# A change to a kernel

A Trainium2 kernel in raw Bass. Each change is traced through the code before it is run; then its result is given, and at the end why.

## The inputs

From the reference program:

~~~python
D_MODEL = 1024
BATCH = 1
SEQ = 512
DEPTH = 1
HEAD_DIM = 64
A_HEADS = 4
IDX_HEADS = 8
IDX_DIM = 32
DSA_TOPK_MAX = 256
B_HEADS = 4
B_KV_HEADS = 2
WINDOW = 128
C_HEADS = 4
MOBA_BLOCK = 256
MOBA_TOPK = 3
MOBA_Q_CHUNK = 64
D_HEADS = 4
Q_BLOCK = 128
N_BRANCH = 4
BRANCH_WIDTH = 4 * HEAD_DIM
PEER_HEADS = 8
N_KEYS = 128
N_EXPERTS = N_KEYS * N_KEYS
PEER_QDIM = 128
PEER_TOPK = 16
PEER_CHUNK = 128
LN_EPS = 1e-5
NEG_INF = -1e30
DEEPNORM_ALPHA = (2 * DEPTH) ** 0.25
DEEPNORM_BETA = (8 * DEPTH) ** -0.25
IN_WIDTHS = (
    A_HEADS * HEAD_DIM, HEAD_DIM, HEAD_DIM,
    IDX_HEADS * IDX_DIM, IDX_DIM, IDX_HEADS,
    B_HEADS * HEAD_DIM, B_KV_HEADS * HEAD_DIM, B_KV_HEADS * HEAD_DIM,
    C_HEADS * HEAD_DIM, C_HEADS * HEAD_DIM, C_HEADS * HEAD_DIM,
    D_HEADS * HEAD_DIM, D_HEADS * HEAD_DIM, D_HEADS * HEAD_DIM,
    N_BRANCH * D_MODEL,
)
IN_COLS = sum(IN_WIDTHS)
V_COLUMN_GROUPS = (2, 8, 11, 14)
kernel_name = 'hybrid_dsa_swa_moba_stickbreak_peer'
def setup_inputs(seed: int = 0) -> dict:
    key = jax.random.key(seed)
    ks = jax.random.split(key, 13)
    nrm = lambda k, shape: jax.random.normal(k, shape, jnp.float32)
    x = nrm(ks[0], (BATCH, SEQ, D_MODEL))
    bounds = np.concatenate([[0], np.cumsum(IN_WIDTHS)])
    col_scale = np.ones((IN_COLS,), np.float32)
    for gi in V_COLUMN_GROUPS:
        col_scale[bounds[gi]:bounds[gi + 1]] = DEEPNORM_BETA
    w_in = nrm(ks[1], (DEPTH, D_MODEL, IN_COLS)) * (D_MODEL ** -0.5) * jnp.asarray(col_scale)
    w_branch = nrm(ks[2], (DEPTH, N_BRANCH, BRANCH_WIDTH, D_MODEL)) * (BRANCH_WIDTH ** -0.5 * DEEPNORM_BETA)
    w_out = nrm(ks[3], (DEPTH, D_MODEL, D_MODEL)) * (D_MODEL ** -0.5 * DEEPNORM_BETA)
    attn_sinks = 0.5 * nrm(ks[4], (DEPTH, B_HEADS))
    ln1_g = 1.0 + 0.02 * nrm(ks[5], (DEPTH, D_MODEL))
    ln1_b = 0.02 * nrm(ks[6], (DEPTH, D_MODEL))
    peer_wq = nrm(ks[7], (DEPTH, D_MODEL, PEER_HEADS * PEER_QDIM)) * (D_MODEL ** -0.5)
    peer_subkeys = nrm(ks[8], (DEPTH, PEER_HEADS, 2, N_KEYS, PEER_QDIM // 2)) * ((PEER_QDIM // 2) ** -0.5)
    peer_u = nrm(ks[9], (DEPTH, N_EXPERTS, D_MODEL)) * (D_MODEL ** -0.5 * DEEPNORM_BETA)
    peer_v = nrm(ks[10], (DEPTH, N_EXPERTS, D_MODEL)) * ((PEER_HEADS * PEER_TOPK) ** -0.5 * DEEPNORM_BETA)
    ln2_g = 1.0 + 0.02 * nrm(ks[11], (DEPTH, D_MODEL))
    ln2_b = 0.02 * nrm(ks[12], (DEPTH, D_MODEL))
    return {'x': x, 'w_in': w_in, 'w_branch': w_branch, 'w_out': w_out, 'attn_sinks': attn_sinks,
            'ln1_g': ln1_g, 'ln1_b': ln1_b, 'peer_wq': peer_wq, 'peer_subkeys': peer_subkeys,
            'peer_u': peer_u, 'peer_v': peer_v, 'ln2_g': ln2_g, 'ln2_b': ln2_b}
def setup_inputs(seed=0):
    import zlib
    import numpy as np
    out = dict(_drawn_inputs(seed))
    spreads = {}
    factors = {'attn_sinks': 8.0,
     'ln1_g': 2.697,
     'ln1_b': 2.731,
     'peer_wq': 4.89,
     'peer_subkeys': 4.872,
     'peer_u': 5.183,
     'peer_v': 4.875,
     'ln2_g': 2.827,
     'ln2_b': 2.887}
    for name, (base, spread) in spreads.items():
        noise = np.random.default_rng([zlib.crc32(name.encode()), seed]).standard_normal(out[name].shape)
        drawn = base * np.exp(spread * noise) if base else spread * noise
        out[name] = jnp.asarray(drawn.astype(out[name].dtype))
    for name, factor in factors.items():
        out[name] = (out[name] * factor).astype(out[name].dtype)
    return out
~~~

## The kernel

This version passes the check below. Parts that the changes do not touch are left out, as marked.

~~~python
import concourse.bass as bass
from concourse import mybir
F32 = mybir.dt.float32
F32R = mybir.dt.float32r
U32 = mybir.dt.uint32
F16 = mybir.dt.float16
ALU = mybir.AluOpType
ACT = mybir.ActivationFunctionType
P = 128
S = 512
NT = S // P
DM = 1024
KC = DM // P
# ... lines 14 to 19 left out
EH, EK = 8, 16
NK = 128
# ... lines 22 to 32 left out
U_OUT = N_ATT + N_MERGE
U_WQ = U_OUT + KC
U_EXP = U_WQ + KC
U_VAL = U_EXP + P
U_END = U_VAL + P
RAW = 4
HI_AHEAD = 3
WARM = 16
LO_AHEAD = 2
TOK = 32
BANK_EXP = N_ATT + 16
DT = S - P
NB = DT // TOK
N_QUAD = DT // 4
MARKED = 8
N_MARK = DT // MARKED
# ... lines 49 to 61 stand in the diff
GATE_GROUP, GELU_GROUP = 16, 4
def dots_by(k):
    for (k0, n0), (k1, n1) in zip(DOT_PACE, DOT_PACE[1:]):
        if k < k1:
# ... lines 66 to 74 stand in the diff
SET = {"C": 0, "B": 0, "D": 6, "A": 6}
SLOPE = {"A": SLOPES[0::3], "B": SLOPES[1::3], "C": SLOPES[2::3]}
V_CHUNK = {"A": 0, "C": 1, "D": 3, "B": 5}
# ... lines 78 to 82 left out
V_UNITS = {2: (9, 0), 7: (4, 1), 8: (5, 2), 13: (10, 3), 14: (11, 4), 20: (4, 5)}
# ... lines 84 to 109 left out
def peer_block(nc, xT, x_rows, w_units, u_units, v_rows, u_rows, sinks, ln1_g, ln1_b, subk, ln2_g, ln2_b,
               gelu_d, gate_d, out):
    base = 16512
    def at(name, kb, shape, dt=F32):
        return nc.alloc_sbuf_tensor_at(name, shape, dt, offset=base + int(kb * 1024))
# ... lines 115 to 119 left out
    R = 80
# ... lines 121 to 138 left out
    iota = at("iota", R + 124, [P, P])
    small = at("small", R + 124.5, [P, 160])
    numbers = at("numbers", R + 125.25, [P, P, 2], F16)
# ... lines 142 to 171 left out
    sub = at("sub", R + 36, [P, NT, 2 * EH * NK])
    cand = at("cand", R + 0, [P, EH, 10, 8])
    s_top = at("s_top", R + 35, [P, EH, 2, EK])
    i_top = at("i_top", R + 9, [P, EH, 2, EK], U32)
    c_top = at("c_top", R + 10, [P, EH, EK])
# ... lines 177 to 190 stand in the diff
    g_own = at("g_own", R + 122, [P, P])
    h_own = at("h_own", R + 122.5, [P, P])
    w_own = at("w_own", R + 123, [P, P])
    u_got = [at(f"u_got{i}", R + kb, [P, DM]) for i, kb in enumerate((36, 40, 116, 44, 48))]
# ... lines 195 to 197 left out
    gelu_in = [at(f"gelu_in{i}", R + 56 + 6 * i, [P, GELU_GROUP, DT]) for i in range(2)]
    gh_hi = at("gh_hi", R + 24, [P, 4, DT], F32R)
    gh_lo = at("gh_lo", R + 30, [P, 4, DT], F32R)
    gh = at("gh", R + 52, [P, 2, DT])
# ... lines 202 to 207 stand in the diff
        "const_in", "kidx_in", "xtok_in", "ln_in", "sk_in", "ln2_in", "out_done"))
    x_in = [sem(f"x_in{i}") for i in range(4)]
    raw_in = [sem(f"raw_in{i}") for i in range(RAW)]
    hi_done, lo_done, unit_done, bank_read = (sem(n) for n in ("hi_done", "lo_done", "unit_done", "bank_read"))
    x_hi, x_lo, consts, const_step, dve_step = (sem(n) for n in (
        "x_hi", "x_lo", "consts", "const_step", "dve_step"))
    score_full, relu_done, idx_added = (sem(n) for n in ("score_full", "relu_done", "idx_added"))
    item_scores, item_read, t_full, t_read_act, t_read_dve, vt_full, vt_read = (sem(n) for n in (
        "item_scores", "item_read", "t_full", "t_read_act", "t_read_dve", "vt_full", "vt_read"))
    nbias_set, exp_done, sink_exp, probs_set = (sem(n) for n in ("nbias_set", "exp_done", "sink_exp", "probs_set"))
    masked_set, abs_set, stick_exp, stick_ln, softplus_set, keep_hi_set, keep_lo_set, signs_set, weight_exp = (sem(n) for n in (
        "masked_set", "abs_set", "stick_exp", "stick_ln", "softplus_set", "keep_hi_set", "keep_lo_set", "signs_set", "weight_exp"))
    pv_done, y_set = sem("pv_done"), sem("y_set")
    y_hi_set, y_lo_set, sig_kept, branch_full, prod_set, merge_step, m_hi_set, m_set = (sem(n) for n in (
        "y_hi_set", "y_lo_set", "sig_kept", "branch_full", "prod_set", "merge_step", "m_hi_set", "m_set"))
    mix_full, norm1_set = sem("mix_full"), sem("norm1_set")
    ffn_full, norm2_set, scaled2_set, last_set = (sem(n) for n in ("ffn_full", "norm2_set", "scaled2_set", "last_set"))
    var_set, std_set, h_set, hT_full, hT_hi, hT_lo = (sem(n) for n in (
        "var_set", "std_set", "h_set", "hT_full", "hT_hi", "hT_lo"))
    sk_zero, sk_hi_set, sk_lo_set, q_hi_set, q_lo_set, sub_full, sub_set = (sem(n) for n in (
        "sk_zero", "sk_hi_set", "sk_lo_set", "q_hi_set", "q_lo_set", "sub_full", "sub_set"))
    lo_pool, lo_dve = sem("lo_pool"), sem("lo_dve")
# ... lines 230 to 237 stand in the diff
    u_in = [sem(f"u_in{i}") for i in range(U_SLOTS)]
    v_in = [sem(f"v_in{i}") for i in range(V_SLOTS)]
    gate_back = [sem(f"gate_back{i}") for i in range(2)]
    gelu_back = [sem(f"gelu_back{i}") for i in range(2)]
    gh_set, gh_hi_set, gh_lo_set, var2_set, std2_set, out_set, shift_set, last_full, last_times_g = (sem(n) for n in (
        "gh_set", "gh_hi_set", "gh_lo_set", "var2_set", "std2_set", "out_set", "shift_set", "last_full", "last_times_g"))
    def wait_lo(engine, n):
        if n < U_EXP + LO_AHEAD:
            engine.wait_ge(lo_done, n + 1)
        else:
            first = U_EXP + LO_AHEAD
            if n < first + P:
                engine.wait_ge(lo_pool, n - first + 1)
            else:
                engine.wait_ge(lo_dve, n - first - P + 1)
# ... lines 253 to 264 left out
    with nc.Block() as block:
        @block.sync
        def _(sp):
# ... lines 268 to 276 left out
            sp.dma_start(sink_t, sinks.to_broadcast([P, NH])).then_inc(const_in, 16)
# ... lines 278 to 285 left out
            sp.dma_start(ln_g[:], ln1_g.to_broadcast([P, DM])).then_inc(ln_in, 16)
            sp.dma_start(ln_b[:], ln1_b.to_broadcast([P, DM])).then_inc(ln_in, 16)
# ... lines 288 to 293 left out
            def load_gates(g, part):
                if g >= 2:
                    sp.wait_ge(gh_set, GATE_GROUP * (g - 1))
                slot = g % 2
                if g == 0:
                    half = GATE_GROUP // 2
# ... lines 300 to 306 stand in the diff
                                 gate_d[3 * part:3 * part + 3, :, first:first + GATE_GROUP, :]
                                 .rearrange("b p j t -> p b j t")).then_inc(gate_back[slot], 16)
            def load_gelu(m):
# ... lines 310 to 312 left out
                first = GELU_GROUP * m - KEPT
                sp.dma_start(gelu_in[m % 2][:], gelu_d[:, first:first + GELU_GROUP, :])\
                    .then_inc(gelu_back[m % 2], 16)
            for j in range(P):
                load_unit(U_EXP + j, u_units[j])
                if j == P - 5:
                    sp.wait_ge(gate_read, N_QUAD)
# ... lines 320 to 329 stand in the diff
                    sp.dma_start(ln2_bt[:], ln2_b.to_broadcast([P, DM])).then_inc(ln2_in, 16)
                if j % GELU_GROUP == 0 and j >= 8 and j // GELU_GROUP < P // GELU_GROUP:
                    load_gelu(j // GELU_GROUP)
                at_group = (j + 10) % GATE_GROUP
# ... lines 334 to 339 left out
            for a in range(2):
                cols = slice(S * a, S * a + S)
                sp.wait_ge(last_set, a + 1)
                sp.dma_start(out[(NT - 1) * P:NT * P, cols], x_tok[:, NT - 1, cols]).then_inc(out_done, 16)
            sp.wait_ge(out_done, 16 * (NT + 1))
        @block.gpsimd
        def _(pool):
# ... lines 347 to 354 left out
            def split_lo(n, in_loop=0):
                pool.wait_ge(hi_done, in_loop + n + 1)
                pool.tensor_tensor(lo_of(n), raw[:, n % RAW, :], hi_of(n).bitcast(F32),
                                   ALU.subtract).then_inc(lo_done, 1)
# ... lines 359 to 380 left out
            pool.iota(iota[:], pattern=[[1, P]], base=0, channel_multiplier=0, **exact).then_inc(consts, 1)
            pool.iota(numbers[:], pattern=[[1, P], [0, 2]], base=0, channel_multiplier=0, **exact)\
                .then_inc(numbers_set, 1)
# ... lines 384 to 392 left out
            def expert_lo(k):
                n = U_EXP + k + LO_AHEAD
                pool.wait_ge(hi_done, n + 1)
# ... lines 396 to 408 stand in the diff
                pool.indirect_dma_start(
                    out=v_got[e % V_SLOTS][:], out_offset=None, in_=v_rows.rearrange("p a d -> (p a) d"),
                    in_offset=bass.IndirectOffsetOnAxis(ap=eid[:, e:e + 1], axis=0)).then_inc(v_in[e % V_SLOTS], 16)
            got = [0]
            def rows_to(n):
                while got[0] < min(n, P):
                    get_u(got[0])
                    got[0] += 1
# ... lines 417 to 426 stand in the diff
            for e in range(P):
                get_v(e)
            pool.wait_ge(ln2_in, 32)
            for t in range(NT - 1):
# ... lines 431 to 434 left out
        def _(act):
            def split_hi(n):
                act.wait_ge(raw_in[n % RAW], 16 * (n // RAW + 1))
                if U_WQ <= n < U_WQ + RAW:
                    act.wait_ge(prod_set, 4 * KC)
                elif U_WQ + RAW <= n < U_EXP:
                    act.wait_ge(unit_done, n - 2 * RAW + 1)
                elif n >= RAW:
                    act.wait_ge(unit_done, n - RAW + 1)
                act.activation(hi_of(n), raw[:, n % RAW, :], ACT.Copy).then_inc(hi_done, 1)
# ... lines 445 to 449 left out
            def v_to_tokens(n):
                act.wait_ge(vt_full, V_ORDER.index(n) + 1)
                act.activation(v_tok[:, V_UNITS[n][1]], ps[:, n % 2, :].rearrange("p (t c) -> p t c", t=NT),
                               ACT.Copy).then_inc(vt_read, 1)
# ... lines 454 to 602 left out
            def gelu_of(j):
                act.wait_ge(unit_done, U_EXP + j + 1)
                kept = j - (P - KEPT)
                if kept >= 0:
                    to = gelu_in[kept // GELU_GROUP][:, kept % GELU_GROUP, :]
                    act.activation(to, ps[:, j % 2, 0:DT], ACT.Gelu).then_inc(bank_read, 1)
                else:
                    if j >= 2:
                        act.wait_ge(gelu_out[j % 2], 16 * (j // 2))
                    act.activation(gelu_t[:, j % 2, :], ps[:, j % 2, 0:DT], ACT.Gelu).then_inc(bank_read, 1)
                    act.wait_ge(bank_read, BANK_EXP + j + 1)
                    act.dma_start(gelu_d[:, j, :], gelu_t[:, j % 2, :]).then_inc(gelu_out[j % 2], 16)
            def expert_unit(j):
                split_hi(U_EXP + j + HI_AHEAD)
                gelu_of(j)
            def take_gates(q):
                body, quad = q // 8, q % 8
                act.wait_ge(gate_full, q + 1)
                if quad == 0 and body >= 2:
                    act.wait_ge(stage_out[body % 2], 16 * (body // 2))
                act.activation(stage[body % 2][:, :, 4 * quad:4 * quad + 4],
                               ps[:, 2 + q % 3, :].rearrange("p (t j) -> p j t", t=4), ACT.Copy,
                               scale=1.0 / GATE_SCALE).then_inc(gate_read, 1)
                if quad == 7:
                    store_gates(body)
            def store_gates(body):
                act.wait_ge(gate_read, 8 * body + 8)
                act.dma_start(gate_d[body].rearrange("p j t -> p (j t)"),
                              stage[body % 2][:].rearrange("p j t -> p (j t)")).then_inc(stage_out[body % 2], 16)
            def gate_exp(b):
                act.wait_ge(gexp_in, b + 1)
                act.activation(pick[:, 2, :], pick[:, 2, :], ACT.Exp).then_inc(gexp_done, 1)
            for k in range(FIRST_UNITS):
                expert_unit(k)
                if k == FIRST_UNITS - 4:
                    gate_exp(0)
# ... lines 639 to 656 stand in the diff
                act.activation(x_tok[:, t, :], x_tok[:, t, :], ACT.Identity, scale=rstd[:, t:t + 1],
                               bias=newton[:, t:t + 1]).then_inc(norm2_set, 1)
            def gh_high(j):
                act.wait_ge(gh_set, j + 1)
                if j >= 4:
                    act.wait_ge(unit_done, U_VAL + j - 3)
                act.activation(gh_hi[:, j % 4, :], gh[:, j % 2, :], ACT.Copy).then_inc(gh_hi_set, 1)
# ... lines 664 to 670 stand in the diff
            act.wait_ge(dot_done, P)
            act.activation(h_own[:], h_own[:], ACT.Gelu).then_inc(own_gelu, 1)
            for j in range(P):
                if U_VAL + j + HI_AHEAD < U_END:
# ... lines 675 to 683 left out
        def _(dve):
# ... lines 685 to 689 left out
            for c in range(0, KC, 2):
                dve.wait_ge(x_hi, c // 2 + 1)
                dve.tensor_tensor(tok_lo[:, c:c + 2, :], x_raw[:, c:c + 2, :], tok_hi[:, c:c + 2, :].bitcast(F32),
                                  ALU.subtract).then_inc(x_lo, 1)
# ... lines 694 to 698 left out
            for s in range(3 * IH):
# ... lines 700 to 706 left out
                else:
                    ins = dve.scalar_tensor_tensor(acc, tmp[:, s % 2, :n], w, acc, ALU.mult, ALU.add)
# ... lines 709 to 721 left out
            def scores(s):
# ... lines 723 to 751 left out
                else:
                    first, last = slice(0, i * P), slice(i * P, n)
# ... lines 754 to 896 left out
            def hT_low(t):
                dve.wait_ge(hT_hi, t + 1)
                dve.tensor_tensor(tok_lo[:, :, t * P:(t + 1) * P],
                                  ps[:, 2 * t:2 * t + 2, :].rearrange("p a (c q) -> p (a c) q", c=4),
                                  tok_hi[:, :, t * P:(t + 1) * P].bitcast(F32), ALU.subtract).then_inc(hT_lo, 1)
# ... lines 902 to 919 left out
            def settled(ins):
                n_step[0] += 1
                ins.then_inc(route_step, 1)
                dve.wait_ge(route_step, n_step[0])
            def value_lo(k):
                n = U_VAL + k + LO_AHEAD
                dve.wait_ge(hi_done, n + 1)
# ... lines 927 to 935 stand in the diff
                if e < 2:
                    dve.tensor_scalar(own[e][:], v_got[e % V_SLOTS][:], w_own[:, e:e + 1], None, ALU.mult)\
                        .then_inc(fma_done, 1)
                else:
# ... lines 940 to 946 stand in the diff
                for h, p in halves:
                    if (h, p) == (EH // 2, 0):
                        between()
# ... lines 950 to 999 left out
                settled(ins)
                dve.tensor_tensor(pick[:, 2, :].rearrange("p (h k) -> p h k", h=EH), c_top[:],
                                  c_top[:, :, 0:1].to_broadcast([P, EH, EK]), ALU.subtract).then_inc(gexp_in, 1)
# ... lines 1003 to 1011 stand in the diff
                settled(dve.tensor_scalar(c_eight[:], pos, 7, 8, ALU.bitwise_and, ALU.bitwise_or))
                dve.scalar_tensor_tensor(c_last[:], c_line[:], 9.0, c_eight[:], ALU.is_equal, ALU.mult)
                dve.scalar_tensor_tensor(c_second[:], c_line[:], 1.0, c_eight[:], ALU.is_equal, ALU.mult)
                settled(dve.scalar_tensor_tensor(c_other[:], c_line[:], 9.0, c_low[:], ALU.is_lt, ALU.mult))
                dve.scalar_tensor_tensor(c_row[:], c_line[:], -1.0, c_last[:], ALU.add, ALU.max)
# ... lines 1017 to 1034 stand in the diff
                dve.wait_ge(gexp_done, b + 1)
                g = pick[:, 2, :].rearrange("p (h k) -> p h k", h=EH)
                settled(dve.tensor_reduce(g_sum[:, 0, :], g, mybir.AxisListType.X, ALU.add))
                settled(dve.reciprocal(g_sum[:, 1, :], g_sum[:, 0, :]))
                to = g_own if b == 0 else pick[:, 2, :]
                dve.tensor_tensor(to[:].rearrange("p (h k) -> p h k", h=EH), g,
                                  g_sum[:, 1, :].unsqueeze(2).to_broadcast([P, EH, EK]), ALU.mult)\
# ... lines 1042 to 1077 stand in the diff
                    dve.wait_ge(gelu_back[m % 2], 16 * (m // 2))
                dve.tensor_tensor(gh[:, j % 2, :].rearrange("p (b t) -> p b t", b=NB),
                                  gate_in[g % 2][:, :, j % GATE_GROUP, :],
                                  gelu_in[m % 2][:, j % GELU_GROUP, :].rearrange("p (b t) -> p b t", b=NB), ALU.mult)\
                    .then_inc(gh_set, 1)
            def gh_low(j):
                dve.wait_ge(gh_hi_set, j + 1)
                dve.tensor_tensor(gh_lo[:, j % 4, :], gh[:, j % 2, :], gh_hi[:, j % 4, :].bitcast(F32),
                                  ALU.subtract).then_inc(gh_lo_set, 1)
# ... lines 1087 to 1107 left out
            def dots_to(n):
                while dots[0] < min(n, P):
                    dot(dots[0])
                    dots[0] += 1
# ... lines 1112 to 1116 left out
                    fma(fmas[0])
                    fmas[0] += 1
            dve.wait_ge(q_lo_set, EH)
# ... lines 1120 to 1144 stand in the diff
                        for i in range(2):
                            dve.wait_ge(gelu_out[i], 16 * (P - KEPT) // 2)
                    times_gelu(j - (P - 3))
# ... lines 1148 to 1167 left out
        def _(pe):
# ... lines 1169 to 1172 left out
            def project(n, bank):
# ... lines 1174 to 1177 left out
                for c in range(KC):
                    cols = slice(c * P, (c + 1) * P)
                    last = three(to, w_hi[:, s, cols], w_lo[:, s, cols], tok_hi[:, c, tokens], tok_lo[:, c, tokens],
# ... lines 1181 to 1190 left out
            def v_to_tokens(n):
                pe.wait_ge(bank_read, n + 1)
                for t in range(NT):
                    last = pe.transpose(ps[:, n % 2, t * P:(t + 1) * P], projT[:, V_UNITS[n][0], t * P:(t + 1) * P],
# ... lines 1195 to 1232 left out
            def weights(s):
# ... lines 1234 to 1236 left out
                if kind == "D":
# ... lines 1238 to 1240 left out
                    for kt in range(i + 1):
                        to = ps[:, 4 + kt // 2, 2 * P * (kt % 2):2 * P * (kt % 2) + 2 * P].rearrange("p (b q) -> p b q", b=2)
                        for k2 in range(kt, i + 1):
                            signs, keys = (after_r if k2 == kt else ones_r)[:], slice(k2 * P, (k2 + 1) * P)
                            pe.matmul(to, signs, keep_hi[s % 2][:, :, keys], start=k2 == kt, stop=False)
                            last = pe.matmul(to, signs, keep_lo[s % 2][:, :, keys], start=False, stop=k2 == i)
                else:
                    pe.wait_ge(probs_set, 2 * (soft_item(s) + 1))
                    for ab in range(2):
                        for j in range(keys_of(kind, i)[1] // P):
                            block_ = slice(j * P, (j + 1) * P)
                            last = pe.transpose(ps[:, 4 + ab, block_], row[s % 2][:, ab, block_], ident[:])
# ... lines 1253 to 1347 left out
            def fill_to(count):
                while filled[0] < count:
# ... lines 1350 to 1355 left out
                    last = three(ps[:, n % 2, :], w_hi[:, n % RAW, cols], w_lo[:, n % RAW, cols],
# ... lines 1357 to 1391 left out
            def add_tile(n, t, l_hi, l_lo, start, stop, column):
# ... lines 1393 to 1398 left out
                for o, wh, wl in h:
                    last = pe.matmul(o, l_lo[:, tile_], wh, start=False, stop=stop)
                return last
            def last_halves(first, t, operands, column):
                tile_ = slice(column * P, (column + 1) * P)
                for a in range(2):
                    o, cols = ps[:, 2 * t + a, :], slice(a * S, a * S + S)
                    for k in range(RAW):
                        s, (l_hi, l_lo) = (first + k) % RAW, operands(k)
                        last = three(o, l_hi[:, tile_], l_lo[:, tile_], w_hi[:, s, cols], w_lo[:, s, cols],
                                     False, k == RAW - 1)
                    last.then_inc(last_full, 1)
            def last_units(first, tiles, ready, operands, full, between, before=0):
                for t in tiles:
                    for k in range(RAW):
# ... lines 1414 to 1417 left out
                        last = add_tile(n, t, *operands(k), False, k == RAW - 1, t - before)
# ... lines 1419 to 1423 left out
            def transpose_h(t):
                pe.wait_ge(h_set, t + 1)
                for c in range(KC):
                    last = pe.transpose(ps[:, 2 * t + c // 4, (c % 4) * P:(c % 4 + 1) * P],
                                        x_tok[:, t, c * P:(c + 1) * P], ident[:])
                last.then_inc(hT_full, 1)
            def project_half(n, bank, half):
# ... lines 1431 to 1433 left out
                for c in range(KC):
                    cols = slice(c * P, (c + 1) * P)
                    last = three(ps[:, bank, tokens], hi_of(n)[:, cols], lo_of(n)[:, cols],
# ... lines 1437 to 1440 left out
            for c in range(RAW):
                pe.wait_ge(lo_done, U_OUT + c + 1)
                pe.wait_ge(m_set, c + 1)
                for t in ((0, 3, 1, 2) if c == 0 else range(NT)):
# ... lines 1445 to 1448 left out
                    last = add_tile(U_OUT + c, t, m_hi[:, c, :], m_lo[:, c, :], c == 0, False, t)
# ... lines 1450 to 1458 left out
            pe.wait_ge(hT_lo, NT)
# ... lines 1460 to 1467 left out
            for f in range(16):
# ... lines 1469 to 1471 left out
                for a in range(2):
                    h = 2 * (f % 4) + a
                    tile_ = slice(t * P, (t + 1) * P)
                    last = three(ps[:, 2 + f % 4, 2 * NK * a:2 * NK * a + 2 * NK], q_hi[:, h, tile_], q_lo[:, h, tile_],
                                 sk_hi[:, h, :], sk_lo[:, h, :], True, True)
                last.then_inc(sub_full, 1)
            def expert_unit(j):
                if j >= 2:
                    pe.wait_ge(bank_read, BANK_EXP + j - 1)
                project(U_EXP + j, j % 2)
            def turn_picks(b):
                pe.wait_ge(pick_set, b + 1)
                for k in range(3):
# ... lines 1485 to 1512 stand in the diff
                n = U_VAL + j
                wait_lo(pe, n)
                pe.wait_ge(gh_lo_set, j + 1)
                for t in range(1, NT):
                    last = add_tile(n, t, gh_hi[:, j % 4, :], gh_lo[:, j % 4, :], j == 0, False, t - 1)
                last.then_inc(unit_done, 1)
            pe.wait_ge(gate_read, N_QUAD)
            for j in range(P - RAW):
                value_unit(j)
            last_units(U_END - RAW, range(1, NT - 1), lambda k: pe.wait_ge(gh_lo_set, P - RAW + k + 1),
# ... lines 1523 to 1526 left out
def kernel(x, w_in, w_branch, w_out, attn_sinks, ln1_g, ln1_b, peer_wq, peer_subkeys,
# ... lines 1528 to 1541 left out
    gate = [w["g"][:, (g % 4) * DM + (g // 4) * P:(g % 4) * DM + (g // 4) * P + P] for g in range(32)]
# ... lines 1543 to 1581 left out
~~~

## The check

Each version is built for the chip and then run in the instruction-level simulator with its race detector on. The run must end, and the outputs must be finite and agree with the reference within bounds. A version can fail by a data race, a semaphore race, a deadlock, NaN or inf, wrong values, a read of memory that it has not written, or a refusal by the build. The simulator fills memory that was never written with NaN and refuses most reads of bytes that still belong to an earlier tile.

## Change 1, to the kernel above

~~~diff
--- before.py
+++ after.py
@@ -49,13 +49,11 @@
 PIECES = 2
 GATE_SCALE = 2.0 ** 15
 FIRST_UNITS = 16
-STEPS = 15
-ROUTE_AT = {1: FIRST_UNITS, 2: 57, 3: 89}
-MARK_AT = {1: 30, 2: 62, 3: 94}
-MARK_UNITS = {1: 27, 2: 27, 3: 22}
-TAIL = MARK_AT[3] + MARK_UNITS[3]
-DOT_PACE = ((FIRST_UNITS + 6, 0), (MARK_AT[1], 3), (ROUTE_AT[2], 33), (MARK_AT[2], 35), (ROUTE_AT[3], 65),
-            (MARK_AT[3], 67), (TAIL, 109), (P - 2, P))
+STEPS = 22
+MARK_AT = {1: 33, 2: 64, 3: 95, 4: 115}
+TAIL = MARK_AT[4]
+DOT_PACE = ((FIRST_UNITS + 5, 0), (MARK_AT[1], 11), (MARK_AT[2], 45), (MARK_AT[3], 79), (TAIL, 110), (P - 3, P))
+EARLY, EARLY_SLOTS = 10, 3
 U_SLOTS, V_SLOTS = 5, 6
 FMA_START, FMA_END = 2, P - 12
 KEPT = 8
@@ -66,9 +64,18 @@
             return n0 + (n1 - n0) * max(0, k + 1 - k0) // (k1 - k0)
     return P
 def groups_by(b, k):
-    return P // MARKED * (b - 1) + P // MARKED * k // MARK_UNITS[b]
-def groups_in(b, k):
-    return range(groups_by(b, k), groups_by(b, k + 1))
+    return P // MARKED * (b - 1) + P // MARKED * k // (MARK_AT[b + 1] - MARK_AT[b])
+def groups_in(j):
+    b = marking_at(j)
+    return range(groups_by(b, j - MARK_AT[b]), groups_by(b, j - MARK_AT[b] + 1)) if b else range(0)
+def marking_at(j):
+    return sum(j >= MARK_AT[b] for b in range(1, NT)) if j < TAIL else 0
+def row_slot(e):
+    return e % EARLY_SLOTS if e < EARLY else (e - EARLY) % U_SLOTS
+def slot_uses(e):
+    return sum(row_slot(i) == row_slot(e) for i in range(e))
+def slot_free(e):
+    return max((i + 1 for i in range(e) if row_slot(i) == row_slot(e)), default=0)
 HEADS = [("C", h) for h in range(NH)] + [("D", h) for h in range(NH)] + \
         [("B", h) for h in (0, 2, 1, 3)] + [("A", h) for h in range(NH)]
 Y_SLOT = {"A": 0, "B": 2, "C": 4, "D": 6}
@@ -177,14 +184,15 @@
     c_pos = at("c_pos", R + 10.5, [P, EH, EK], U32)
     c_row = at("c_row", R + 11, [P, EH * EK])
     c_col = at("c_col", R + 11.5, [P, EH * EK])
-    c_line, c_low, c_eight = (at(f"c_part{i}", R + 4 + 0.5 * i, [P, EH * EK], U32) for i in range(3))
-    c_last, c_second, c_other = (at(f"c_part{i}", R + 4 + 0.5 * i, [P, EH * EK]) for i in range(3, 6))
+    c_line, c_low, c_eight = (at(f"c_part{i}", R + 6.5 + 0.5 * i, [P, EH * EK], U32) for i in range(3))
+    c_last, c_second, c_other = (at(f"c_part{i + 3}", R + kb, [P, EH * EK]) for i, kb in enumerate((8, 8.5, 13.5)))
     pick = at("pick", R + 12, [P, 3, P])
-    marks = at("marks", R + 14.5, [P, 4, P], F16)
+    mark_keys = at("mark_keys", R + 14.5, [P, P // 2, 2, 2], F16)
+    mark_gates = at("mark_gates", R + 15, [P, P // 2, 2, 2], F16)
+    low_gates = at("low_gates", R + 14, [P, P])
     g_sum = at("g_sum", R + 15.5, [P, 2, EH])
-    match = at("match", R + 28, [P, 2, MARKED // 2, P, 2], F16)
-    left = at("left", R + 16, [P, 3, MARKED // 2, P, 2], F16)
-    right = [at(f"right{i}", R + kb, [P, 3, MARKED // 2, P, 2], F16) for i, kb in enumerate((22, 2.5))]
+    hits = at("hits", R + 16, [P, 3, MARKED // 2, 2, P, 2], F16)
+    right = [at(f"right{i}", R + kb, [P, MARKED // 2, PIECES, P, 2], F16) for i, kb in enumerate((28, 2.5))]
     gelu_t = at("gelu_t", R + 32, [P, 2, DT])
     stage = [at(f"stage{i}", R + 84 + 16 * i, [P, P, TOK]) for i in range(2)]
     eid = at("eid", R + 121.5, [P, P], U32)
@@ -202,6 +210,8 @@
     ln2_gt = at("ln2_gt", 72, [P, DM])
     ln2_bt = at("ln2_bt", 76, [P, DM])
     ps = nc.alloc_psum_tensor("ps", [P, 8, S], F32)
+    ranks = ps[:, 5, DT:DT + EK]
+    top_keys = [ps[:, 5, P * p:P * p + EH * EK].rearrange("p (h c) -> p h c", h=EH) for p in range(2)]
     def sem(name):
         return nc.alloc_semaphore(name)
     const_in, kidx_in, xtok_in, ln_in, sk_in, ln2_in, out_done = (sem(n) for n in (
@@ -230,8 +240,8 @@
     gelu_out = [sem(f"gelu_out{i}") for i in range(2)]
     route_step, gexp_in, gexp_done, pick_set, pickT_full, pickT_set = (sem(n) for n in (
         "route_step", "gexp_in", "gexp_done", "pick_set", "pickT_full", "pickT_set"))
-    match_set, right_set, gate_full, gate_read, marks_step, numbers_set = (sem(n) for n in (
-        "match_set", "right_set", "gate_full", "gate_read", "marks_step", "numbers_set"))
+    match_set, right_set, low_set, first_gates, gate_full, gate_read, marks_step, numbers_set = (sem(n) for n in (
+        "match_set", "right_set", "low_set", "first_gates", "gate_full", "gate_read", "marks_step", "numbers_set"))
     stage_out = [sem(f"stage_out{i}") for i in range(2)]
     eid_set, dot_done, own_gelu, fma_done, own_x = (sem(n) for n in (
         "eid_set", "dot_done", "own_gelu", "fma_done", "own_x"))
@@ -300,7 +310,7 @@
                     first = (P - KEPT, 0)[part]
                     sp.dma_start(gate_in[slot][:, :, half * part:half * part + half, :],
                                  gate_d[:, :, first:first + half, :].rearrange("b p j t -> p b j t"))\
-                        .then_inc(gate_back[slot], 16)
+                        .then_inc(gate_back[slot] if part else first_gates, 16)
                 else:
                     first = GATE_GROUP * g - KEPT
                     sp.dma_start(gate_in[slot][:, 3 * part:3 * part + 3, :, :],
@@ -320,10 +330,10 @@
                     for s in range(2):
                         sp.wait_ge(stage_out[s], 16 * (NB // 2))
                     load_gates(0, 0)
-                if j == P - 4:
-                    load_gates(0, 1)
             for j in range(P):
                 load_unit(U_VAL + j, v_rows[:, (j - KEPT) % P, :])
+                if j == 2:
+                    load_gates(0, 1)
                 if j == 5:
                     sp.wait_ge(unit_done, U_VAL)
                     sp.dma_start(ln2_gt[:], ln2_g.to_broadcast([P, DM])).then_inc(ln2_in, 16)
@@ -396,13 +406,13 @@
                 pool.tensor_tensor(w_lo[:, n % RAW, :], raw[:, n % RAW, :], w_hi[:, n % RAW, :].bitcast(F32),
                                    ALU.subtract).then_inc(lo_pool, 1)
             def get_u(e):
-                if e >= U_SLOTS:
-                    pool.wait_ge(dot_done, e - U_SLOTS + 1)
-                elif e == 3:
+                if e == EARLY + EARLY_SLOTS:
                     pool.wait_ge(pick_set, 2)
+                if slot_free(e):
+                    pool.wait_ge(dot_done, slot_free(e))
                 pool.indirect_dma_start(
-                    out=u_got[e % U_SLOTS][:], out_offset=None, in_=u_rows,
-                    in_offset=bass.IndirectOffsetOnAxis(ap=eid[:, e:e + 1], axis=0)).then_inc(u_in[e % U_SLOTS], 16)
+                    out=u_got[row_slot(e)][:], out_offset=None, in_=u_rows,
+                    in_offset=bass.IndirectOffsetOnAxis(ap=eid[:, e:e + 1], axis=0)).then_inc(u_in[row_slot(e)], 16)
             def get_v(e):
                 if e >= V_SLOTS:
                     pool.wait_ge(fma_done, e - V_SLOTS + 1)
@@ -417,10 +427,12 @@
             for k in range(FIRST_UNITS):
                 expert_lo(k)
             pool.wait_ge(eid_set, 1)
-            rows_to(3)
+            rows_to(EARLY_SLOTS)
             for k in range(FIRST_UNITS, P):
+                rows_to(min(EARLY, dots_by(k - 1) + EARLY_SLOTS) if k < MARK_AT[1] + 1 else dots_by(k - 1) + U_SLOTS)
+                if marking_at(k):
+                    pool.wait_ge(right_set, max(1, groups_by(marking_at(k), k - MARK_AT[marking_at(k)] + 1)))
                 expert_lo(k)
-                rows_to(dots_by(k - 1) + U_SLOTS if k >= MARK_AT[1] else 3)
             rows_to(P)
             for s in range(2):
                 pool.wait_ge(stage_out[s], 16 * (NB // 2))
@@ -639,18 +651,25 @@
             def take_group(m):
                 take_gates(2 * m)
                 take_gates(2 * m + 1)
-            for b in range(1, NT):
-                for j in range(ROUTE_AT[b], MARK_AT[b]):
-                    expert_unit(j)
-                    if j == ROUTE_AT[b] and b > 1:
-                        for m in groups_in(b - 1, MARK_UNITS[b - 1] - 1):
-                            take_group(m)
-                    if j == (MARK_AT[b] - 3 if b == 1 else ROUTE_AT[b] + 1):
-                        gate_exp(b)
-                for k in range(MARK_UNITS[b]):
-                    for m in groups_in(b, k - 1) if k > 0 else ():
-                        take_group(m)
-                    expert_unit(MARK_AT[b] + k)
+            def low_products(m):
+                act.wait_ge(match_set, m + 1)
+                if m >= 2:
+                    act.wait_ge(gate_full, 2 * (m - 1))
+                for t in range(MARKED):
+                    tok = MARKED * (m % (P // MARKED)) + t
+                    ins = act.activation(right[m % 2][:, t // 2, 1, :, t % 2], hits[:, m % 3, t // 2, 1, :, t % 2],
+                                         ACT.Copy, scale=low_gates[:, tok:tok + 1])
+                ins.then_inc(low_set, 1)
+            for j in range(FIRST_UNITS, TAIL):
+                for m in groups_in(j - 1):
+                    take_group(m)
+                split_hi(U_EXP + j + HI_AHEAD)
+                for m in groups_in(j):
+                    if m < 2 * P // MARKED:
+                        low_products(m)
+                gelu_of(j)
+                if j + 6 in (MARK_AT[1] + 3, MARK_AT[2], MARK_AT[3]):
+                    gate_exp(marking_at(j) + 1)
             def finish_norm(t):
                 root(t, var2_set, std2_set)
                 act.wait_ge(shift_set, t + 1)
@@ -664,7 +683,7 @@
             for j in range(TAIL, P):
                 expert_unit(j)
                 if j == TAIL:
-                    for m in groups_in(3, MARK_UNITS[3] - 1):
+                    for m in groups_in(TAIL - 1):
                         take_group(m)
                 if j >= P - 3:
                     gh_high(j - (P - 3))
@@ -927,9 +946,9 @@
                 dve.tensor_tensor(w_lo[:, n % RAW, :], raw[:, n % RAW, :], w_hi[:, n % RAW, :].bitcast(F32),
                                   ALU.subtract).then_inc(lo_dve, 1)
             def dot(e):
-                dve.wait_ge(u_in[e % U_SLOTS], 16 * (e // U_SLOTS + 1))
+                dve.wait_ge(u_in[row_slot(e)], 16 * (slot_uses(e) + 1))
                 dve.tensor_tensor_reduce(
-                    out=u_got[e % U_SLOTS][:], in0=u_got[e % U_SLOTS][:], in1=ps[:, 6:8, :].rearrange("p a n -> p (a n)"), scale=1.0, scalar=0.0,
+                    out=u_got[row_slot(e)][:], in0=u_got[row_slot(e)][:], in1=ps[:, 6:8, :].rearrange("p a n -> p (a n)"), scale=1.0, scalar=0.0,
                     op0=ALU.mult, op1=ALU.add, accum_out=h_own[:, e:e + 1]).then_inc(dot_done, 1)
             def fma(e):
                 dve.wait_ge(v_in[e % V_SLOTS], 16 * (e // V_SLOTS + 1))
@@ -940,7 +959,7 @@
                     dve.wait_ge(fma_done, e - 1)
                     dve.scalar_tensor_tensor(own[e % 2][:], v_got[e % V_SLOTS][:], w_own[:, e:e + 1], own[e % 2][:],
                                              ALU.mult, ALU.add).then_inc(fma_done, 1)
-            def route(b, between=lambda: None, marks_end=lambda: None, dots_here=lambda: None):
+            def route(b, between=lambda: None):
                 halves = [(h, p) for h in range(EH) for p in range(2)]
                 work = sub[:, b, :].rearrange("p (h s k) -> p h s k", h=EH, s=2)
                 dve.wait_ge(sub_set, 4 * b + 4)
@@ -1003,9 +1022,7 @@
                 for h in range(EH):
                     ins = dve.max_index(c_pos[:, h, 8:16], c_top[:, h, 8:16], rows[:, h, :])
                 settled(ins)
-                marks_end()
-                if b > 1:
-                    dve.wait_ge(gate_full, 32 * (b - 1))
+                between()
                 pos = c_pos[:].rearrange("p h k -> p (h k)")
                 dve.tensor_scalar(c_line[:], pos, 3, None, ALU.logical_shift_right)
                 dve.tensor_scalar(c_low[:], pos, 7, None, ALU.bitwise_and)
@@ -1017,18 +1034,21 @@
                 settled(dve.tensor_tensor(c_col[:], c_second[:], c_other[:], ALU.max))
                 if b == 0:
                     dve.wait_ge(sub_set, 16)
-                elif b > 1:
-                    dve.wait_ge(gate_read, 32 * (b - 1))
-                hot = ps[:, 2:6, :].rearrange("p a (k c) -> p (a k) c", c=EK)
+                    dve.tensor_copy(ranks, iota[:, 0:EK])
+                for p in range(2):
+                    ins = dve.tensor_copy(top_keys[p], i_top[:, :, p, :])
+                settled(ins)
+                hot = sub[:, b, :].rearrange("p (k c) -> p k c", c=EK)
                 for p, rank in ((0, c_row), (1, c_col)):
                     settled(dve.tensor_tensor(hot, rank[:].unsqueeze(2).to_broadcast([P, EH * EK, EK]),
-                                              iota[:, 0:EK].unsqueeze(1).to_broadcast([P, EH * EK, EK]),
-                                              ALU.is_equal))
+                                              ranks.unsqueeze(1).to_broadcast([P, EH * EK, EK]), ALU.is_equal))
+                    between()
                     by_head = hot.rearrange("p (h k) c -> p h k c", h=EH)
                     settled(dve.tensor_tensor(by_head, by_head,
-                                              i_top[:, :, p, :].unsqueeze(2).to_broadcast([P, EH, EK, EK]), ALU.mult))
+                                              top_keys[p].unsqueeze(2).to_broadcast([P, EH, EK, EK]), ALU.mult))
+                    between()
                     settled(dve.tensor_reduce(pick[:, p, :], hot, mybir.AxisListType.X, ALU.add))
-                    dots_here()
+                    between()
                 if b == 0:
                     dve.scalar_tensor_tensor(eid[:], pick[:, 0, :], float(NK), pick[:, 1, :], ALU.mult, ALU.add)\
                         .then_inc(eid_set, 1)
@@ -1042,36 +1062,50 @@
                     .then_inc(pick_set, 1)
             def spread_picks(b):
                 dve.wait_ge(pickT_full, b)
-                gate = ps[:, 5, 2 * P:3 * P]
-                dve.tensor_copy(marks[:, 0:2, :].rearrange("p a t -> p (a t)"), ps[:, 5, 0:2 * P])
-                dve.tensor_scalar(marks[:, 2, :], gate, GATE_SCALE, None, ALU.mult).then_inc(marks_step, 1)
-                dve.wait_ge(marks_step, 2 * b - 1)
-                dve.scalar_tensor_tensor(marks[:, 3, :], gate, GATE_SCALE, marks[:, 2, :], ALU.mult, ALU.subtract)\
-                    .then_inc(marks_step, 1)
-                dve.wait_ge(marks_step, 2 * b)
+                if b > 1:
+                    dve.wait_ge(right_set, P // MARKED * (b - 1))
+                    dve.wait_ge(low_set, P // MARKED * (b - 1))
+                gate = ps[:, 5, 2 * P:3 * P].rearrange("p (g t) -> p g t", t=2)
+                dve.tensor_copy(mark_keys[:], ps[:, 5, 0:2 * P].rearrange("p (a g t) -> p g a t", a=2, t=2))
+                dve.tensor_scalar(mark_gates[:, :, 0, :], gate, GATE_SCALE, None, ALU.mult).then_inc(marks_step, 1)
+                dve.wait_ge(marks_step, 3 * b - 2)
+                dve.scalar_tensor_tensor(mark_gates[:, :, 1, :], gate, GATE_SCALE, mark_gates[:, :, 0, :],
+                                         ALU.mult, ALU.subtract).then_inc(marks_step, 1)
+                dve.wait_ge(marks_step, 3 * b - 1)
+                dve.tensor_copy(low_gates[:].rearrange("p (g t) -> p g t", t=2), mark_gates[:, :, 1, :]).then_inc(marks_step, 1)
+                dve.wait_ge(marks_step, 3 * b)
             def mark(m):
-                s, tok = m % 3, slice(MARKED * (m % (P // MARKED)), MARKED * (m % (P // MARKED)) + MARKED)
+                s, pair = m % 3, MARKED // 2 * (m % (P // MARKED))
+                pairs = slice(pair, pair + MARKED // 2)
                 if m == 0:
                     dve.wait_ge(numbers_set, 1)
                 if m >= 3:
                     dve.wait_ge(gate_full, 2 * (m - 2))
-                first, second, *gate = (marks[:, a, tok].rearrange("p (g t) -> p g t", t=2).unsqueeze(2)
-                                        .to_broadcast([P, MARKED // 2, P, 2]) for a in range(2 + PIECES))
-                each = numbers[:].unsqueeze(1).to_broadcast([P, MARKED // 2, P, 2])
+                dve.tensor_tensor(hits[:, s].rearrange("p g a c t -> p (g a) c t"),
+                                  numbers[:].unsqueeze(1).to_broadcast([P, MARKED, P, 2]),
+                                  mark_keys[:, pairs].rearrange("p g a t -> p (g a) t").unsqueeze(2)
+                                  .to_broadcast([P, MARKED, P, 2]), ALU.is_equal).then_inc(match_set, 1)
                 if m >= 2:
-                    dve.wait_ge(right_set, m - 1)
-                dve.tensor_tensor(match[:, m % 2], each, second, ALU.is_equal).then_inc(match_set, 1)
-                dve.tensor_tensor(left[:, s], each, first, ALU.is_equal)
+                    dve.wait_ge(gate_full, 2 * (m - 1))
                 dve.wait_ge(match_set, m + 1)
-                for i in range(PIECES):
-                    ins = dve.tensor_tensor(right[i][:, s], match[:, m % 2], gate[i], ALU.mult)
-                ins.then_inc(right_set, 1)
+                if m < 2 * P // MARKED:
+                    dve.tensor_tensor(right[m % 2][:, :, 0], hits[:, s, :, 1],
+                                      mark_gates[:, pairs, 0, :].unsqueeze(2).to_broadcast([P, MARKED // 2, P, 2]),
+                                      ALU.mult).then_inc(right_set, 1)
+                    return
+                dve.tensor_tensor(right[m % 2][:], hits[:, s, :, 1].unsqueeze(2).to_broadcast([P, MARKED // 2, PIECES, P, 2]),
+                                  mark_gates[:, pairs].unsqueeze(3).to_broadcast([P, MARKED // 2, PIECES, P, 2]),
+                                  ALU.mult).then_inc(right_set, 1)
             def times_gelu(j):
                 g, m = j // GATE_GROUP, j // GELU_GROUP
                 if j >= 2:
                     dve.wait_ge(gh_lo_set, j - 1)
-                if j % GATE_GROUP == 0:
-                    dve.wait_ge(gate_back[g % 2], 64 * (g // 2 + 1) - (32 if g % 2 == 0 else 0))
+                if j == 0:
+                    dve.wait_ge(first_gates, 16)
+                elif j == GATE_GROUP // 2:
+                    dve.wait_ge(gate_back[0], 16)
+                elif j % GATE_GROUP == 0:
+                    dve.wait_ge(gate_back[g % 2], 64 * (g // 2 + 1) - (48 if g % 2 == 0 else 0))
                 if j < KEPT:
                     dve.wait_ge(bank_read, BANK_EXP + P - KEPT + j + 1)
                 elif j % GELU_GROUP == 0:
@@ -1120,25 +1154,23 @@
             dve.tensor_copy(ps[:, 6:8, :].rearrange("p a n -> p (a n)"), x_tok[:, 0, :]).then_inc(own_x, 1)
             route(0)
             dve.wait_ge(own_x, 1)
-            marked, asked = [0], [0]
-            def mark_units_to(b, n):
-                while marked[0] < n:
-                    for m in groups_in(b, marked[0]):
+            marked, asked = [FIRST_UNITS], [0]
+            def mark_units_to(j):
+                while marked[0] < j:
+                    for m in groups_in(marked[0]):
                         mark(m)
-                    dots_to(dots_by(MARK_AT[b] + marked[0]))
+                    dots_to(dots_by(marked[0]))
                     marked[0] += 1
-            def next_marks(b):
+            def next_units(b):
+                first, last = (FIRST_UNITS, MARK_AT[1] - 1) if b == 0 else (MARK_AT[b], MARK_AT[b + 1] - 2)
                 asked[0] += 1
-                mark_units_to(b, MARK_UNITS[b] * asked[0] // STEPS)
-            route(1, dots_here=lambda: dots_to(dots_by(MARK_AT[1] - 1)))
+                mark_units_to(first + (last - first) * asked[0] // STEPS)
             for b in range(1, NT):
+                asked[0] = 0
+                route(b, lambda: next_units(b - 1))
+                mark_units_to(MARK_AT[b])
                 spread_picks(b)
-                marked[0], asked[0] = 0, 0
-                if b + 1 < NT:
-                    route(b + 1, lambda: next_marks(b), lambda: mark_units_to(b, MARK_UNITS[b]),
-                          lambda: dots_to(dots_by(MARK_AT[b + 1] - 1)))
-                else:
-                    mark_units_to(b, MARK_UNITS[b])
+            mark_units_to(TAIL)
             for j in range(TAIL, P):
                 if j >= P - 3:
                     if j == P - 3:
@@ -1485,28 +1517,28 @@
                     last = pe.transpose(ps[:, 5, k * P:(k + 1) * P], pick[:, k, :], ident[:])
                 last.then_inc(pickT_full, 1)
             def gates_of(q):
-                s = q // 2 % 3
-                pe.wait_ge(right_set, q // 2 + 1)
+                m = q // 2
+                pe.wait_ge(right_set, m + 1)
+                if m < 2 * P // MARKED:
+                    pe.wait_ge(low_set, m + 1)
                 if q >= 3:
                     pe.wait_ge(gate_read, q - 2)
                 for t in range(4):
                     at_ = 4 * (q % 2) + t
                     for i in range(PIECES):
-                        last = pe.matmul(ps[:, 2 + q % 3, t * P:(t + 1) * P], left[:, s, at_ // 2, :, at_ % 2],
-                                         right[i][:, s, at_ // 2, :, at_ % 2], start=i == 0, stop=i == PIECES - 1)
+                        last = pe.matmul(ps[:, 2 + q % 3, t * P:(t + 1) * P], hits[:, m % 3, at_ // 2, 0, :, at_ % 2],
+                                         right[m % 2][:, at_ // 2, i, :, at_ % 2], start=i == 0, stop=i == PIECES - 1)
                 last.then_inc(gate_full, 1)
             for j in range(1, FIRST_UNITS):
                 expert_unit(j)
             pe.wait_ge(sub_set, 16)
-            for b in range(1, NT):
-                for j in range(ROUTE_AT[b], MARK_AT[b]):
-                    expert_unit(j)
-                turn_picks(b)
-                for k in range(MARK_UNITS[b]):
-                    expert_unit(MARK_AT[b] + k)
-                    for m in groups_in(b, k):
-                        gates_of(2 * m)
-                        gates_of(2 * m + 1)
+            for j in range(FIRST_UNITS, TAIL):
+                expert_unit(j)
+                if j + 1 in (MARK_AT[1], MARK_AT[2], MARK_AT[3]):
+                    turn_picks(marking_at(j) + 1)
+                for m in groups_in(j):
+                    gates_of(2 * m)
+                    gates_of(2 * m + 1)
             for j in range(TAIL, P):
                 expert_unit(j)
             def value_unit(j):
~~~

### Trace

1. The diff, hunk by hunk.
   - Constants: STEPS 22, MARK_AT {33, 64, 95, 115}, a new DOT_PACE, EARLY 10, EARLY_SLOTS 3.
   - Helpers: `groups_in(j)`, `marking_at`, `row_slot`, `slot_uses`, `slot_free`.
   - SBUF: the `c_*` parts move. `mark_keys`, `mark_gates`, `low_gates` and `hits` are new, and `right` is reshaped.
   - PSUM: `ranks` and `top_keys` go in bank 5.
   - Semaphores: `low_set` and `first_gates` are new.
   - SP: `load_gates(0, 1)` moves to value unit 2, and part 0 signals `first_gates`.
   - Pool: `get_u` uses the new slots, and the loop changes its row pacing and gains a `right_set` wait.
   - ACT: `low_products` is added and the unit loop is one run from 16 to 115.
   - DVE: `dot` uses the new slots. `route` puts `hot` in `sub` and calls `between` more often. `spread_picks`, `mark`, `times_gelu` and the outer loop are rewritten.
   - PE: `gates_of` reads `hits` and `right[m % 2]`, and the loop is flattened.

2. SBUF map in KiB past R.
   - `cand` 0–2.5, `right[1]` 4096 B at 2.5–6.5, `c_line`/`c_low`/`c_eight` 6.5–8, `c_last` 8–8.5, `c_second` 8.5–9.
   - `i_top` 9–10, `c_top` to `c_col` 10–12, `pick` 12–13.5, `c_other` 13.5–14, `low_gates` 14–14.5, `mark_keys` 512 B to 15, `mark_gates` to 15.5.
   - `hits` is 6144 fp16 elements, 12288 B, 16–28. `right[0]` is 28–32, and `gelu_t` begins at 32.
   - None of these overlap.

3. Does `hot = sub[:, b, :]` meet the row buffers? `sub[:, 0]` is 36–44, which is `u_got` 0 and 1. `sub[:, 1]` is 44–52, which is slots 3 and 4. Slots 0 to 2 start after `eid_set`, which follows the last read of `hot` for b = 0. Slot 3 is first used at e = 13, where `if e == EARLY + EARLY_SLOTS: pool.wait_ge(pick_set, 2)` stands, and `pick_set` 2 ends route(1). This closes.

4. Bank 5. `top_keys` takes columns 0–255 and `ranks` takes 384–399. `turn_picks(b)` writes columns 0–383 after `pick_set` b+1, which follows the last read of `top_keys` in route(b). `spread_picks(b)` waits `pickT_full` b before route(b+1) rewrites the bank. The gates use banks 2 to 4. By the Trainium skill's PSUM page a starting TensorE write clears status bits and not data, so `ranks` survives. The single-source copies and the `tensor_tensor` calls each have at most one PSUM input. This closes.

5. `gate_exp` positions. ACT calls it at j = 30, 58 and 89 with b = 1, 2 and 3. DVE's wait for `gexp_done` b+1 comes at the end of route(b). ACT at j = 30 needs PE unit 30, which needs Pool's `expert_lo(28)`.

6. Row pacing before marking. `dots_by(k)` for 21 ≤ k < 33 is `11 * (k - 20) // 12`.
   - k = 28 gives 7, k = 29 gives 8, k = 31 gives 10, k = 32 gives 11.
   - Pool at k = 30 runs `rows_to(min(10, 8 + 3))` = 10 rows. Row 9 is in slot 0 with `slot_free(9)` = 7.
   - DVE makes its seventh dot, `dot(6)`, at its unit 28, and row 6 was asked for at Pool k = 26, where `dots_by(25)` = 4 gives 7 rows. No cycle here.

7. Can Pool get past k = 33? The lines are `rows_to(min(EARLY, dots_by(k - 1) + EARLY_SLOTS) if k < MARK_AT[1] + 1 else dots_by(k - 1) + U_SLOTS)` and then `if marking_at(k): pool.wait_ge(right_set, max(1, ...))`.
   - `MARK_AT[1] + 1` is 34, so k = 33 still takes the first form: `min(10, dots_by(32) + 3)` = `min(10, 14)` = 10. Rows 0 to 9 only have been asked for.
   - `marking_at(33)` is 1 and `groups_by(1, 1)` = 16·1 // 31 = 0, so the wait is `right_set >= 1`.
   - Row 10 is asked for only at k = 34, where the limit becomes `dots_by(33) + 5` = 17.

8. Who raises `right_set` to 1? Only `mark(0)` on DVE does. `groups_in(33)` is range(0, 0), and `groups_in(34)` is range(0, 1) since 16·2 // 31 = 1. So `mark(0)` runs in DVE's unit 34, inside `route(2, ...)` at the earliest.

9. What must DVE finish before that? After route(1) comes `mark_units_to(MARK_AT[b])` with b = 1, so `marked` runs up to and including 32 and calls `dots_to(dots_by(32))` = `dots_to(11)`. That traces `dot(10)`.
   - `dot(10)` waits `u_in[row_slot(10)]` at `16 * (slot_uses(10) + 1)`. `row_slot(10)` is 0, and earlier users of slot 0 are e = 0, 3, 6, 9, so the wait is for 80.
   - The four transfers asked for give 64. The fifth is row 10, behind Pool's wait at k = 33.
   - `mark(0)` stands behind `dot(10)` in DVE's stream, so `right_set` stays 0.

10. Could row 10 come from elsewhere? `get_u` is called only from `rows_to`. Before the loop `rows_to(EARLY_SLOTS)` asks for 3 rows, and the final `rows_to(P)` follows the whole loop. Could dot 10 be later? `dots_to` is a plain loop to `min(n, P)`, and unit 32 is before `spread_picks(1)` in any case. Pool waits for DVE and DVE waits for Pool, whatever the timing. PE then stops too, as unit 35 needs the low part from `expert_lo(33)`.

11. Remaining places, briefly.
   - `right[m % 2]` is rewritten after `gate_full >= 2 * (m - 1)`, which covers group m-2. `hits[m % 3]` is rewritten after `gate_full >= 2 * (m - 2)`, which covers group m-3.
   - ACT writes piece 1 of `right` after `match_set` and the same `gate_full` count, and `gates_of` waits on both `right_set` and `low_set` for m < 32.
   - `spread_picks(b)` waits for 16(b-1) on both `right_set` and `low_set` before rewriting the marks, and `low_set` reaches exactly 32 at b = 3.
   - `marks_step` rises 3 per block, matching 3b-2, 3b-1 and 3b.

12. Gate reloads. Slot 0's first half signals `first_gates` (16), and the second half gives `gate_back[0]` 16. Group 2 then waits 64·2 - 48 = 80, which is 16 + 4·16. Slot 1 keeps 64 per group. Counts agree.

13. Weighing. Layout, bank 5 and the semaphore counts hold. The fault is the boundary `k < MARK_AT[1] + 1`: Pool stops at k = 33 with 10 rows asked for, while DVE needs row 10 before it can make the first `right_set`. It is certain on every schedule and nothing wrong comes before it. The forecast is a deadlock.

Verdict before the run: it deadlocks (chance of passing: 3 in 100).

### Result

The version deadlocked.

~~~text
DeadlockException: Deadlock detected!
simulate(): machine quiescent with 19 timeline(s) still parked — deadlock:
  core 0 I-13248: parked on SemWait { wait: SyncWait { sync_type: semaphore, id: 187, ant_name: Some("right_set"), wait_mode: sem_ge_imm, wait_value: Some(1), wait_reg: None }, receive_overhead_ns: 12 }
  core 0 I-1350: parked on SemWait { wait: SyncWait { sync_type: semaphore, id: 187, ant_name: Some("right_set"), wait_mode: sem_ge_imm, wait_value: Some(1), wait_reg: None }, receive_overhead_ns: 8 }
  core 0 I-3709: parked on SemWait { wait: SyncWait { sync_type: semaphore, id: 186, ant_name: Some("match_set"), wait_mode: sem_ge_imm, wait_value: Some(1), wait_reg: None }, receive_overhead_ns: 8 }
[cut]
~~~

## Trying a fix

Steps 7 to 10 found this fault. The parked `right_set` waits for 1 are where Pool stops at k = 33; the `match_set` wait for 1 shows `mark(0)` unissued, behind `dot(10)`. The rest is cut. Row 10 must precede that wait, so the first form must end at k = 32.

~~~diff
--- before.py
+++ after.py
@@ -430,5 +430,5 @@
             rows_to(EARLY_SLOTS)
             for k in range(FIRST_UNITS, P):
-                rows_to(min(EARLY, dots_by(k - 1) + EARLY_SLOTS) if k < MARK_AT[1] + 1 else dots_by(k - 1) + U_SLOTS)
+                rows_to(min(EARLY, dots_by(k - 1) + EARLY_SLOTS) if k < MARK_AT[1] else dots_by(k - 1) + U_SLOTS)
                 if marking_at(k):
                     pool.wait_ge(right_set, max(1, groups_by(marking_at(k), k - MARK_AT[marking_at(k)] + 1)))
~~~

At k = 33 Pool now asks for 11 + 5 = 16 rows before its `right_set` wait. Row 13 waits for `pick_set` 2, which needs only ACT's `gate_exp(1)` at j = 30; row 15 needs `dot(10)`, whose row is already asked for. Then DVE reaches `mark(0)`. Later boundaries at 64 and 95 ask for rows ahead of the marks. The remaining risk is a race or a layout fault in code never reached, including left-out lines. Chance of passing: 85 in 100.

The patched version passed the check.

The pass confirms that asking for row 10 at k = 33 ends the cycle; the patched version was not run on a chip. It cures the fault and gives up no part of the change: `right_set` 1 already followed the new row waits. The first form did not have to end at k = 32: by the code, dropping `max(1, ...)` would also end the cycle. Two corrections. One of the two "parked `right_set` waits for 1" is PE's, in `gates_of(0)`. `pick_set` 2 needs not "only" `gate_exp(1)`, but also route(1)'s dots, up to `dot(9)` if `between` is called all `STEPS` times there (some of those calls are in left-out lines).

## Why change 1 failed

The deciding rule comes from the code: each engine meets its waits in its own order, so a wait must not stand ahead of a load that the wait's signaller needs before it gives that signal. Before the change Pool's unit loop had no wait on `right_set`, and `rows_to` left the capped form at `MARK_AT[1]` itself. A chip would hang too, since these are real semaphore waits (not run).

The trace in hindsight. The forecast was right, and by the real cause. Steps 7 to 9 decided it, and they hold.

Step 10 is false in "PE then stops too, as unit 35 needs the low part from `expert_lo(33)`". `groups_in(34)` is range(0, 1), so PE meets `gates_of(0)` right after unit 34 and parks on `right_set` 1 before unit 35.

The pass of the patched version, which differs only in the unit at which the cap on rows ends, supports the closings on layout, bank 5 and semaphore counts in the simulator. The trace named no second fault, and the deadlock that it found did not rest on left-out lines.

To carry over. When a throttle wait is added to a queue that also issues the loads its signaller needs, evaluate it at the first trip of the phase. A `max(1, ...)` over a count of 0 can demand an event that depends on a load issued one trip later.
